# A change to a kernel

A Trainium2 kernel in raw Bass. Each change is traced through the code before it is run; then its result is given, and at the end why.

## The inputs

From the reference program:

~~~python
D_MODEL = 1024
BATCH = 1
SEQ = 512
DEPTH = 1
CHUNK = 128
RET_HEADS = 4
RET_DK = 128
RET_DV = 256
RET_QK_W = RET_HEADS * RET_DK
RET_V_W = RET_HEADS * RET_DV
SGU_GROUPS = 4
SGU_W = 1024
SGU_GW = SGU_W // SGU_GROUPS
D_FF = 2816
CONV_W = 3
ROPE_BASE = 10000.0
EPS = 1e-6
IN_SPLITS = (RET_QK_W, RET_QK_W, RET_V_W, RET_V_W, SGU_W, SGU_W, D_MODEL, D_MODEL)
IN_W = sum(IN_SPLITS)
HEAD_DIM = 64
A_HEADS = 8
A_KV_HEADS = 2
IDX_HEADS = 8
IDX_DIM = 64
TOPK_MAX = 256
B_HEADS = 8
B_KV_HEADS = 2
WINDOW = 128
Q_BLOCK = 128
D_FF_2 = 4 * D_MODEL
ROPE_THETA = 10000.0
RMS_EPS = 1e-6
LN_EPS = 1e-6
A_Q = A_HEADS * HEAD_DIM
A_KV = A_KV_HEADS * HEAD_DIM
IDX_Q = IDX_HEADS * IDX_DIM
B_Q = B_HEADS * HEAD_DIM
B_KV = B_KV_HEADS * HEAD_DIM
SPLIT_SIZES = (A_Q, A_KV, A_KV, IDX_Q, IDX_DIM, IDX_HEADS, B_Q, B_KV, B_KV, D_MODEL, D_MODEL)
D_IN = sum(SPLIT_SIZES)
_drawn_inputs = setup_inputs
def setup_inputs(seed=0):
    out = dict(first_inputs(seed))
    for name, value in second_inputs(seed + 1).items():
        if name != "x":
            out[name + "_2"] = value
    return out
def setup_inputs(seed=0):
    import zlib
    import numpy as np
    out = dict(_drawn_inputs(seed))
    spreads = {}
    factors = {'sgu_ln_b': 3.733,
     'b_spatial': 4.121,
     'conv_b': 3.042,
     'attn_norm_w_2': 8.0,
     'idx_k_norm_w_2': 8.0,
     'idx_k_norm_b_2': 8.0,
     'sinks_2': 41.012,
     'mlp_norm_w_2': 4.093,
     'final_norm_w_2': 8.05}
    for name, (base, spread) in spreads.items():
        noise = np.random.default_rng([zlib.crc32(name.encode()), seed]).standard_normal(out[name].shape)
        drawn = base * np.exp(spread * noise) if base else spread * noise
        out[name] = __import__('jax').numpy.asarray(drawn.astype(out[name].dtype))
    for name, factor in factors.items():
        out[name] = (out[name] * factor).astype(out[name].dtype)
    return out
~~~

## The kernel

This version passes the check below. Parts that the changes do not touch are left out, as marked.

~~~python
import concourse.bass as bass
from concourse import mybir
from contextlib import ExitStack
P = 128
D = 1024
S = 512
NT = S // P
KT = D // P
RET_H, RET_DK, RET_DV = 4, 128, 256
SGU_G = 4
FF = 2816
FB = FF // P
FF2 = 4096
HD = 64
HEADS, KV_HEADS = 8, 2
TOPK = min(256, S // 4)
EPS = 1e-6
NEG = -1.0e30
LOWEST = -3.0e38
STRIP = (2 * NT - 1) * P
IN1_G = 2 * RET_H * RET_DK + RET_H * RET_DV
IN1_U = IN1_G + RET_H * RET_DV
# ... lines 23 to 31 left out
IB_W = IN2_BQ - IN2_IQ2
PAIRS = 2 * NT * HEADS
TILE = [0, 1, 2, 3, 3, 2, 1, 0]
HEAD = [0, 4, 1, 5, 2, 6, 3, 7]
GA_IN = 7
GA_PARTS = 4 * (KT - GA_IN)
PARTS = [2 + 4 * n for n in range(GA_PARTS)] + [23 + n * 11 // 13 for n in range(13)] + [34, 34, 35]
A_T_AT = [2, 3, 4, 5, 6]
def part_of(n):
    if n < GA_PARTS:
        return 0, GA_IN + n // 4, n % 4, 4
    n -= GA_PARTS
    return 1, n // 2, n % 2, 2
def attention_steps():
    steps = []
    for p in range(PAIRS // 2 + 4):
        step = []
        for kind, back in (("logits", 0), ("probs_T", 2), ("values", 3)):
            if 0 <= p - back < PAIRS // 2:
                step += [(kind, 2 * (p - back)), (kind, 2 * (p - back) + 1)]
        if p > 4 and p % 4 == 3:
            step.append(("out_T", p // 4 - 1))
        step += [("a_T", n) for n, at in enumerate(A_T_AT) if at == p]
        step += [("part", n) for n, at in enumerate(PARTS) if at == p]
        steps.append(step)
    return steps
def in_order(rank):
    return [e for step in ATTENTION for e in sorted(step, key=rank)]
def has_ticket(kind, n):
    if kind == "part":
        return part_of(n)[2] == part_of(n)[3] - 1
    return kind != "values"
ATTENTION = attention_steps()
EVENTS = [e for step in ATTENTION for e in step]
ACT_EVENTS = in_order(lambda e: 0 if e[0] == "probs_T" else 1)
DVE_EVENTS = in_order(lambda e: {"logits": 2 * (e[1] % 2), "probs_T": 1}.get(e[0], 3))
TICKETED = [e for e in EVENTS if has_ticket(*e)]
RETENTION = [("scores", 0), ("scores", 1), ("values", 0), ("scores", 2), ("values", 1),
             ("scores", 3), ("values", 2), ("values", 3)]
TICKETS = [("h1", 8), ("qkvg", 8), ("conv_cols", 1), ("spatial_T", 1), ("vg", 12), ("qk_T", 8), ("g_end", 4), ("ret", 24), ("sv", 8),
# ... lines 72 to 78 left out
UNITS = [("qkvg", 12), ("sv", 4), ("u", 4), ("a_ret", 4), ("y_ret", 4), ("a_sgu", 4), ("y_sgu", 4),
# ... lines 80 to 82 left out
def starts(parts):
    at, out = 0, {}
    for name, n in parts:
        out[name] = at
        at += n
    return out, at
T0, N_TICKETS = starts(TICKETS)
ROTATING, COLUMN_BANK, VALUES_BANK = 5, 5, 6
def banks():
    out, rotating = [], 0
    for t in range(N_TICKETS):
        n = t - T0["attention"]
        if not 0 <= n < len(TICKETED):
            out.append(t % 8)
        elif TICKETED[n][0] == "part":
            out.append(COLUMN_BANK)
        else:
            out.append(rotating % ROTATING)
            rotating += 1
    return out
BANK = banks()
TURN = [BANK[:t].count(BANK[t]) for t in range(N_TICKETS)]
U0, N_UNITS = starts(UNITS)
UNIT = 2048
GIVEN = [0, *range(U0["out1"], N_UNITS)]
JOINT = {phase: U0[phase] + n - 2 for phase, n in (("out1", 4), ("down1", FB // 2), ("out2", 4), ("down2_1", 8))}
NEXT = {"out1": "up1", "down1": "kv_iq", "out2": "up2_0"}
def slot_tables():
    slot, free = {u: u % 2 for u in range(N_UNITS)}, {u: u for u in range(N_UNITS)}
    for phase, u in JOINT.items():
        slot[u], slot[u + 1] = (phase, 0), u % 2
        free[u], free[u + 1] = u - 1, u
        if phase in NEXT:
            slot[u + 2], slot[u + 3] = (u + 1) % 2, (phase, 1)
            free[u + 2], free[u + 3], free[u + 4] = u + 1, u + 1, u + 3
    return slot, free
SLOT, FREE = slot_tables()
def raw_count(u):
    return 32 * (u // 2 + u % 2)
def hi_count(u):
    return sum((v in GIVEN) == (u in GIVEN) for v in range(u + 1))
def event(kind, n):
    return T0["attention"] + TICKETED.index((kind, n))
def column_ticket(which, c):
    return event("part", next(n for n in range(len(PARTS)) if part_of(n)[:2] == (which, c) and has_ticket("part", n)))
B_KV = [T0["b_kv_0"], T0["b_kv_0"] + 1, T0["b_kv_1"], T0["b_kv_1"] + 1]
G_B = [T0["g_b_0"], T0["g_b_1"], T0["g_b_2"]] + [T0["g_b_3"] + n for n in range(5)]
G_A = [T0["g_a"] + c for c in range(GA_IN)] + [column_ticket(0, c) for c in range(GA_IN, KT)]
Y_B = [column_ticket(1, c) for c in range(KT)]
OTB_AT = 40
HI_AT = {1: U0["y_b"], GA_PARTS + 1: U0["y_b"] + 1, GA_PARTS + 9: U0["y_a"]}
def completion_order():
    order = list(range(N_TICKETS))
    for phase, h in (("out1", "h2"), ("down1", "h3"), ("out2", "h4")):
        o, h, k = T0[phase], T0[h], T0["kv_iq"]
        after = [o, o + 1, o + 2, o + 3, o + 4, h, h + 1, o + 5, o + 6, h + 2, h + 3, o + 7]
        if phase == "down1":
            after += [k, h + 4, h + 5, k + 1, h + 6, h + 7, k + 2, k + 3]
        for n, t in enumerate(after):
            order[t] = o + n
    return order
ORDER = completion_order()
class Count:
    def __init__(self, engine, sem):
        self.engine, self.sem, self.n = engine, sem, 0
    def up(self, instruction):
        instruction.then_inc(self.sem, 1)
        self.n += 1
    def wait(self):
        if self.n:
            self.engine.wait_ge(self.sem, self.n)
    def take(self, n=1):
        self.n += n
        self.engine.wait_ge(self.sem, self.n)
def two_blocks(nc: bass.Bass, a, out: bass.AP):
    f32 = mybir.dt.float32
    f32r = mybir.dt.float32r
    ALU = mybir.AluOpType
    ACT = mybir.ActivationFunctionType
    ctx = ExitStack()
    with ctx:
        BASE = (nc.sbuf_base + 31) // 32 * 32
        KB = 1024
        def at(name, shape, offset, dt=f32):
            return nc.alloc_sbuf_tensor_at(name, shape, dt, offset=int(BASE + offset))
# ... lines 168 to 172 left out
        raw = at("raw", [P, 2, UNIT], 48 * KB)
# ... lines 174 to 182 left out
        cells = at("cells", [P, 208], small0 + 3776)
        A = small0 + 3776 + 832
# ... lines 185 to 190 left out
        lg = cells[:, 24:32]
        nm = cells[:, 32:48].rearrange("p (t h) -> p t h", t=2)
        rs = cells[:, 48:64].rearrange("p (t h) -> p t h", t=2)
        ri = cells[:, 64:80].rearrange("p (t h) -> p t h", t=2)
        sink_e = cells[:, 80:96].rearrange("p (t h) -> p t h", t=2)
        zero = cells[:, 176:177]
        gm = [cells[:, 96 + 8 * n:104 + 8 * n] for n in range(8)]
# ... lines 198 to 231 left out
        B2 = ib0 + 4 * NT * IB_W
# ... lines 233 to 235 left out
        oTb = at("oTb", [P, NT, S], B2)
# ... lines 237 to 246 left out
        probs_T = at("probs_T", [P, 4, S], B2 + 40 * KB)
        rope_u = at("rope_u", [P, 2, S], B2 + 40 * KB)
        above = at("above", [P, S], B2 + 40 * KB)
        equal = at("equal", [P, S], B2 + 42 * KB)
        upto = at("upto", [P, S], B2 + 44 * KB)
        o2 = at("o2", [P, 2, S], B2 + 48 * KB)
        ik2 = at("ik2", [P, NT, 2, HD], B2 + 50 * KB)
        ik_gain = at("ik_gain", [P, 2, HD], B2 + 52 * KB)
        ik_stat = at("ik_stat", [P, 64], B2 + int(52.5 * KB))
# ... lines 256 to 263 left out
        oTa_hi = at("oTa_hi", [P, NT, S], 32 * KB, f32r)
        oTa_lo = at("oTa_lo", [P, NT, S], 40 * KB, f32r)
# ... lines 266 to 274 left out
        def slot_of(u):
            s = SLOT[u]
            return (w_hi[:, s, :], w_lo[:, s, :]) if s in (0, 1) else [tile[:, :] for tile in spare[s]]
        ps = ctx.enter_context(nc.psum_tensor("ps", [P, 8, S], f32))
        def sem(name):
            return ctx.enter_context(nc.semaphore(name))
# ... lines 281 to 283 left out
        raw_loaded = [sem(f"raw_loaded{s}") for s in range(2)]
        unit_hi = sem("unit_hi")
        hi_given = sem("hi_given")
        unit_split = sem("unit_split")
# ... lines 288 to 296 left out
        evacuated = [sem(f"evacuated{b}") for b in range(8)]
# ... lines 298 to 332 left out
        probs_made = sem("probs_made")
        sigmoids_made = sem("sigmoids_made")
        sinks_arg = sem("sinks_arg")
        sinks_exp = sem("sinks_exp")
        o2_made = sem("o2_made")
        values_made = sem("values_made")
        squared = sem("squared")
        f2_hi_made = sem("f2_hi_made")
        f2_made = sem("f2_made")
        out_made = sem("out_made")
        stored = sem("stored")
        def bank(t):
            return ps[:, BANK[t], :]
        def await_psum(engine, t, i=0):
            engine.wait_ge(psum_ready, i * 8 + (ORDER[t] + 1))
        def await_evacuated(engine, t, i=0):
            engine.wait_ge(evacuated[BANK[t]], i + (TURN[t] + 1))
        block = ctx.enter_context(nc.Block())
        @block.sync
        def _(sp):
            def load(u, src, k, i=0, per=0):
                if u >= 2 or per:
                    sp.wait_ge(unit_split, i * (2 * per) + 2 * (u - 1))
                if len(src.shape) == 4:
                    dst = raw[:, u % 2, :].rearrange("p (k h n) -> p k h n", k=k, h=2)
                    parts = [(dst[:, :, h, :], src[:, :, h, :]) for h in range(2)]
                else:
                    dst = raw[:, u % 2, 0:k * src.shape[2]].rearrange("p (k n) -> p k n", k=k)
                    parts = [(dst[:, h:h + k // 2, :], src[:, h:h + k // 2, :]) for h in (0, k // 2)]
                for h, (part, of) in enumerate(parts):
                    sp.dma_start(part, of).then_inc(raw_loaded[u % 2] if u or per else first_loaded[h], 16)
            def load_x(t):
                sp.dma_start(x[:, t, :], a["x"][0, t * P:(t + 1) * P, :]).then_inc(x_loaded[t], 16)
            load_x(0)
            load_x(1)
            def rows(name):
                return a[name].rearrange("(k p) n -> p k n", p=P)
            def wide(name, c, n=512):
                w = rows(name)
                return [w[:, h * 4:h * 4 + 4, c:c + n] for h in range(2)]
# ... lines 373 to 379 left out
            for src, dst in ((a["rope1"], rope1), (a["distance"], distance), (a["rope2"], rope2), (a["band"], band)):
                sp.dma_start(dst[:], src).then_inc(tables_loaded, 16)
            sp.dma_start(lg, a["ret_decay_logit"].rearrange("a h -> (a h)").partition_broadcast(P)).then_inc(
                tables_loaded, 16)
            sp.dma_start(sink, a["sinks"][0, :].partition_broadcast(P)).then_inc(tables_loaded, 16)
            sp.dma_start(spatial[:, :, :], a["w_spatial"].rearrange("g p q -> p g q")).then_inc(tables_loaded, 16)
            sp.dma_start(conv_rows[:, 0:3, :], a["conv_w"].rearrange("t (j c) -> j t c", c=P)).then_inc(
                tables_loaded, 16)
            sp.dma_start(conv_rows[:, 3, :], a["conv_b"].rearrange("(j c) -> j c", c=P)).then_inc(tables_loaded, 16)
            for h, src in enumerate(wide("w_in", 512)):
                load(u + 2 + h, src, 4)
# ... lines 391 to 397 left out
            def narrow(phase, name, c, n=4):
                for j in range(n):
                    load(U0[phase] + j, rows(name)[:, :, c + j * 256:c + j * 256 + 256], KT)
# ... lines 401 to 405 left out
            def long(phase, name, n, row0=0):
                w = rows(name)
                with sp.Fori(0, n // 2) as i:
                    for j in range(2):
                        load(U0[phase] + j, w[:, bass.ds(i * 4 + (row0 + 2 * j), 2), :], 2, i, 2)
                if n % 2:
                    load(U0[phase] + n - 1, w[:, row0 + 2 * n - 2:row0 + 2 * n, :], 2)
# ... lines 413 to 419 left out
            def load_wide2(phase, c, n=512):
                for h, src in enumerate(wide("w_in2", c, n)):
                    load(U0[phase] + h, src, 4)
# ... lines 423 to 428 left out
            narrow("g_a", "w_in2", IN2_GA)
            for phase, name in (("y_b", "w_branch_b"), ("y_a", "w_branch_a")):
                for j in range(2):
                    load(U0[phase] + j, rows(name)[:, :, j * 512:j * 512 + 512], 4)
            long("out2", "w_out2", 4)
            w_up2 = rows("w_up2")
            for half in range(2):
# ... lines 436 to 440 left out
            for t in range(NT - 1):
                sp.wait_ge(out_made, t + 1)
                sp.dma_start(out[0, t * P:(t + 1) * P, :], out_rows[:, t, :]).then_inc(stored, 16)
            sp.wait_ge(out_made, NT)
            sp.dma_start(out[0, S - P:S, 0:D // 2], out_rows[:, NT - 1, 0:D // 2]).then_inc(stored, 16)
            sp.wait_ge(stored, 16 * (NT + 1))
        @block.gpsimd
        def _(pool):
            def split(u, i=0, n=UNIT):
# ... lines 450 to 452 left out
                if not given:
                    pool.wait_ge(raw_loaded[s], i * 32 + raw_count(u))
                    if u >= 2:
                        pool.wait_ge(unit_started, i * 2 + FREE[u])
# ... lines 457 to 459 left out
                for half in range(2):
                    c = slice(half * n // 2, (half + 1) * n // 2)
                    nc.gpsimd.tensor_tensor(lo[:, c], raw[:, s, c], hi[:, c].bitcast(f32),
                                            ALU.subtract).then_inc(unit_split, 1)
            def split_all(u, end):
                if u % 2:
                    split(u)
                    u += 1
                with pool.Fori(0, (end - u) // 2) as i:
                    for s in range(2):
                        split(u + s, i)
                if (end - u) % 2:
                    split(end - 1)
            nc.gpsimd.memset(zero, 0.0).then_inc(zero_set, 1)
            pool.wait_ge(zero_set, 1)
            pool.wait_ge(hi_given, 1)
            pool.wait_ge(unit_split, 1)
            half = slice(UNIT // 2, UNIT)
            nc.gpsimd.tensor_tensor(w_lo[:, 0, half], raw[:, 0, half], w_hi[:, 0, half].bitcast(f32),
                                    ALU.subtract).then_inc(unit_split, 1)
            split(1)
            split_all(2, U0["out1"])
# ... lines 482 to 493 left out
        def _(pe):
            h_in = Count(pe, h_made)
            def claim(t, i=0):
                if TURN[t]:
                    pe.wait_ge(evacuated[BANK[t]], i + TURN[t])
            def three(dst, a_hi, a_lo, b_hi, b_lo, start, stop):
                first = nc.tensor.matmul(dst, a_hi, b_hi, start=start, stop=False)
                nc.tensor.matmul(dst, a_hi, b_lo, start=False, stop=False)
                return first, nc.tensor.matmul(dst, a_lo, b_hi, start=False, stop=stop)
            def weights(u, k, n, i=0, per=0, wait=True):
                if wait:
                    pe.wait_ge(unit_split, i * (2 * per) + 2 * (u + 1))
                pair = slot_of(u + per)
                return [w[:, 0:k * n].rearrange("p (k n) -> p k n", k=k) for w in pair]
# ... lines 508 to 526 left out
            def column(u, t, k, n, c, r_hi, r_lo, i=0, per=0, ready=None):
                hi, lo = weights(u, k, n, i, per, wait=c == 0)
                claim(t, i)
                for kk in range(k):
                    if ready:
                        ready(kk)
                    cc = slice(c * P, (c + 1) * P)
                    first, last = three(bank(t), hi[:, kk, cc], lo[:, kk, cc], r_hi[:, kk, :],
                                        r_lo[:, kk, :], kk == 0, kk == k - 1)
                    if c == 0 and kk == 0:
                        first.then_inc(unit_started, 1)
                last.then_inc(psum_ready, 1)
            def unit_T(u, t, k, n, r_hi, r_lo, i=0, per=0, ready=None):
                for c in range(n // P):
                    column(u, t + c, k, n, c, r_hi, r_lo, i, per, None if c else ready)
# ... lines 542 to 607 left out
            def long(phase, n, l_hi, l_lo, ready, after=None):
                for j in range(n - 2):
                    unit_L(U0[phase] + j, T0[phase], 2 * j, l_hi, l_lo, j == 0, False, ready)
                if phase in JOINT:
                    last_two_L(U0[phase] + n - 2, T0[phase], 2 * n - 4, l_hi, l_lo, ready, after)
                else:
                    for j in range(n - 2, n):
                        unit_L(U0[phase] + j, T0[phase], 2 * j, l_hi, l_lo, False, j == n - 1, ready)
            def transposes(t, blocks, width=P):
                claim(t)
                for n, src in enumerate(blocks):
                    k = src.shape[0]
                    last = nc.tensor.transpose(ps[:, BANK[t], n * width:n * width + width], src, ident[0:k, 0:k])
                last.then_inc(psum_ready, 1)
            def h_transposes(phase, tt):
                h_in.take()
                for half in range(2):
                    transposes(T0[phase] + 2 * tt + half,
                               [h_rows[:, 4 * half + n, tt * P:(tt + 1) * P] for n in range(4)])
            def warm(t, n):
                for _ in range(n):
                    nc.tensor.matmul(bank(t), idle[:, 0:P], idle[:, P:P + S], start=True, stop=True)
            def await_h(phase, tt):
                for half in range(2):
                    await_evacuated(pe, T0[phase] + 2 * tt + half)
            def narrow(phase, r_hi, r_lo, ready=None):
                for j in range(4):
                    unit_T(U0[phase] + j, T0[phase] + 2 * j, KT, 256, r_hi, r_lo, ready=ready if j == 0 else None)
            def wide(phase, n=512):
                for h in range(2):
                    unit_N(U0[phase] + h, T0[phase], 4, n, 4 * h, h == 0, h == 1)
            def table_transposes():
                pe.wait_ge(tables_loaded, 16 * 9)
                transposes(T0["conv_cols"], [conv_rows[:, n, :] for n in range(4)], 2 * FB)
                transposes(T0["spatial_T"], [spatial[:, g, :] for g in range(SGU_G)])
# ... lines 643 to 725 left out
            def head_pairs(src, tt, t):
                transposes(t, [src[:, tt, r * P:(r + 1) * P] for r in range(4)])
            def await_tickets(base, n):
                for t in range(base, base + n):
                    await_evacuated(pe, t)
            def index_scores(tt):
                n = (tt + 1) * P
                for h in range(HEADS):
                    t = T0[f"index{tt}"] + h
                    claim(t)
                    r = slice(HD * (h % 2), HD * (h % 2) + HD)
                    nc.tensor.matmul(ps[:, BANK[t], 0:n], qT_a[r, h // 2, tt * P:(tt + 1) * P], kT_a[r, 0:n],
                                     start=True, stop=True).then_inc(psum_ready, 1)
            def gb_column(c):
                column(U0["g_b"] + c // 2, G_B[c], KT, 256, c % 2, hT_hi, hT_lo)
# ... lines 741 to 782 left out
            def column_part(n):
# ... lines 784 to 799 left out
                if part == parts - 1:
                    last.then_inc(psum_ready, 1)
            def swa_value(kb, g):
                return bkv[:, kb, P + g * HD:P + (g + 1) * HD]
            def dsa_value(kb, g):
                return kn[:, kb, P + g * HD:P + (g + 1) * HD]
            await_tickets(T0["b_T"], 5)
            for kind, s in EVENTS:
# ... lines 808 to 817 left out
                    continue
                if kind == "out_T":
                    t = event("out_T", s)
                    pe.wait_ge(o2_made, s + 1)
                    transposes(t, [o2[:, s % 2, n * P:(n + 1) * P] for n in range(4)])
                    continue
                turn, h = s // HEADS, HEAD[s % HEADS]
                branch, tt = turn // NT, TILE[turn]
                k0 = 0 if branch else max(tt - 1, 0)
                nk = tt + 1 - k0
                if kind == "logits":
                    t = event("logits", s)
                    q, k = (qT_a, kT_a) if branch else (qT_b, kT_b)
                    if branch and s == NT * HEADS:
                        for n in range(5):
                            await_evacuated(pe, event("a_T", n))
                    claim(t)
                    r = slice(HD * (h // 4), HD * (h // 4) + HD)
                    nc.tensor.matmul(ps[:, BANK[t], 0:nk * P], q[r, h % 4, tt * P:(tt + 1) * P],
                                     k[r, k0 * P:(tt + 1) * P], start=True, stop=True).then_inc(psum_ready, 1)
                elif kind == "probs_T":
                    pe.wait_ge(probs_made, s + 1)
                    transposes(event("probs_T", s), [probs[:, s % 4, n * P:(n + 1) * P] for n in range(nk)])
                else:
                    value = dsa_value if branch else swa_value
                    b = VALUES_BANK + turn % 2
                    if s % HEADS == 0 and turn < 2:
                        await_evacuated(pe, max(t for t in range(T0["attention"]) if BANK[t] == b))
                    elif s % HEADS == 0:
                        pe.wait_ge(o2_made, turn - 1)
                    await_evacuated(pe, event("probs_T", s))
                    for n in range(nk):
                        last = nc.tensor.matmul(ps[:, b, h * HD:(h + 1) * HD], probs_T[:, s % 4, n * P:(n + 1) * P],
                                                value(k0 + n, h // 4), start=n == 0, stop=n == nk - 1)
                    last.then_inc(values_made, 1)
            for turn in range(NT, 2 * NT):
                await_evacuated(pe, event("out_T", turn))
            for j in range(2):
                unit_T(U0["y_a"] + j, T0["y_a"] + 4 * j, 4, 512, oTa_hi, oTa_lo)
            long("out2", 4, m2_hi, m2_lo, ready=lambda k: pe.wait_ge(lo_made, 2 * KT + NT + k + 1), after="h4")
            for half in range(2):
                t, u = T0[f"up2_{half}"], U0[f"up2_{half}"]
# ... lines 860 to 863 left out
                long(f"down2_{half}", 8, f2_hi, f2_lo,
                     ready=lambda k, half=half: pe.wait_ge(f2_made, 16 * half + k + 1))
        FIRST_ACT = [("B", 0), ("B", 1), ("W", 0), ("W", 1), ("C", 0), ("B", 2), ("B", 3), ("C", 1), ("C", 2), ("C", 3)]
        FIRST_DVE = [("B", 0), ("W", 0), ("C", 0), ("B", 1), ("B", 2), ("C", 1), ("B", 3), ("C", 2), ("C", 3)]
        STEPS = [("A", 0), ("B", 0), ("A", 1), ("C", 0), ("B", 1), ("A", 2), ("C", 1), ("B", 2),
                 ("A", 3), ("C", 2), ("B", 3), ("C", 3)]
        @block.scalar
        def _(act):
# ... lines 872 to 875 left out
            hot_in = Count(act, hot)
            def evacuate(t, dst, func, src=None):
                await_psum(act, t)
                nc.scalar.activation(dst, bank(t) if src is None else src, func).then_inc(evacuated[BANK[t]], 1)
            def give_hi(u, i=0, per=0, started=False, n=UNIT):
                s = u % 2
                act.wait_ge(raw_loaded[s], i * (16 * per) + raw_count(u))
                if started:
                    act.wait_ge(unit_started, FREE[u])
                nc.scalar.activation(slot_of(u)[0][:, 0:n], raw[:, s, 0:n], ACT.Copy).then_inc(hi_given, 1)
            def load_gain(n, src):
                act.dma_start(gain[:, n, :], src.partition_broadcast(P)).then_inc(gains_loaded, 16)
            def boundary(kind, tin, tout):
                step.up(nc.scalar.activation(sq[:, 1:2], eps, ACT.Sqrt))
                for which, tt in FIRST_ACT if kind == "none" else STEPS:
                    tok = slice(tt * P, (tt + 1) * P)
                    rms_out.wait()
                    if which == "A" and kind == "norm":
                        b = BANK[tin + 2 * tt]
                        await_psum(act, tin + 2 * tt + 1)
                        step.up(nc.scalar.activation(h_added[:, :, tok],
                                                     ps[:, b:b + 2, :].rearrange("p b (k n) -> p (b k) n", k=4),
# ... lines 898 to 901 left out
                    elif which == "W":
                        half = slice(tt * UNIT // 2, (tt + 1) * UNIT // 2)
                        act.wait_ge(first_loaded[tt], 16)
                        nc.scalar.activation(w_hi[:, 0, half], raw[:, 0, half], ACT.Copy).then_inc(
                            hi_given if tt else first_hi, 1)
                    elif which == "B" and tout is None and tt == NT - 1:
# ... lines 908 to 944 left out
            def decay_exp(h):
                act.wait_ge(decay_arg, h + 1)
                nc.scalar.activation(decay[:, h % 2, :], decay[:, h % 2, :], ACT.Exp).then_inc(decay_made, 1)
# ... lines 948 to 1050 left out
            def evacuate_pairs(t, dst):
                evacuate(t, dst.rearrange("p (r g d) -> p g r d", r=4, g=2), ACT.Copy,
                         bank(t).rearrange("p (g r d) -> p g r d", g=2, r=4))
            def evacuate_T(base, dst):
                for tt in range(NT):
                    evacuate(base + tt, dst[:, :, tt * P:(tt + 1) * P], ACT.Copy,
                             bank(base + tt).rearrange("p (r n) -> p r n", r=4))
            def index_positive(tt):
                n = (tt + 1) * P
                for h in range(HEADS):
                    s = (tt - 1) * HEADS + h
                    t = T0[f"index{tt}"] + h
                    await_psum(act, t)
                    if s >= HEADS:
                        act.wait_ge(hot, 2 * KT + s - HEADS + 1)
                    nc.scalar.activation(relu[:, h, 0:n], ps[:, BANK[t], 0:n],
                                         ACT.Relu).then_inc(evacuated[BANK[t]], 1)
            def evacuate_bkv(tt):
                evacuate(B_KV[tt], bkv[:, tt, :], ACT.Copy, ps[:, BANK[B_KV[tt]], 0:2 * P])
            def gate_b(c):
                evacuate(G_B[c], sig_b[:, c, :], ACT.Sigmoid)
# ... lines 1072 to 1113 left out
            give_hi(U0["g_a"] + 1, started=True)
            act.wait_ge(hot, 2 * KT + (NT - 1) * HEADS)
            for c in range(GA_IN):
                evacuate(G_A[c], sig_a[:, c, :], ACT.Sigmoid)
                if c in (1, 3):
                    give_hi(U0["g_a"] + c // 2 + 2, started=True)
            for kind, s in ACT_EVENTS:
                if kind == "logits":
                    turn, h = s // HEADS, HEAD[s % HEADS]
                    nk = TILE[turn] + 1 if turn >= NT else min(TILE[turn] + 1, 2)
                    if s % HEADS == 0 and turn >= 2:
                        act.wait_ge(o2_made, turn - 1)
                    await_evacuated(act, event("logits", s))
                    nc.scalar.activation(probs[:, s % 4, 0:nk * P], probs[:, s % 4, 0:nk * P], ACT.Exp,
                                         bias=nm[:, turn % 2, h:h + 1], scale=-1.0,
                                         accum_out=rs[:, turn % 2, h:h + 1]).then_inc(probs_made, 1)
                    if s % HEADS == HEADS - 1 and turn < NT:
                        act.wait_ge(sinks_arg, turn + 1)
                        nc.scalar.activation(sink_e[:, turn % 2, :], sink_e[:, turn % 2, :],
                                             ACT.Exp).then_inc(sinks_exp, 1)
                    k = s - OTB_AT
                    if k == 0:
                        await_evacuated(act, event("out_T", NT - 1))
                    if 0 <= k < NT:
                        hi_out.up(nc.scalar.activation(oTb_hi[:, k, :], oTb[:, k, :], ACT.Copy))
                elif kind == "probs_T" and s % 2:
                    turn = s // HEADS
                    nk = TILE[turn] + 1 if turn >= NT else min(TILE[turn] + 1, 2)
                    t = event("probs_T", s)
                    if s >= 4:
                        act.wait_ge(values_made, s - 3)
                    evacuate(t, probs_T[:, s % 4, 0:nk * P], ACT.Copy, ps[:, BANK[t], 0:nk * P])
                elif kind == "out_T":
                    t = event("out_T", s)
                    view = bank(t).rearrange("p (k n) -> p k n", k=4)
                    tok = slice(TILE[s] * P, (TILE[s] + 1) * P)
                    if s < NT:
                        evacuate(t, oTb[:, :, tok], ACT.Copy, view)
                    else:
                        await_psum(act, t)
                        hi_out.up(nc.scalar.activation(oTa_hi[:, :, tok], view, ACT.Copy))
                elif kind == "a_T":
                    t = event("a_T", s)
                    if s < NT:
# ... lines 1158 to 1167 left out
            give_hi(U0["y_a"] + 1, started=True)
            await_evacuated(act, event("logits", PAIRS - 1))
            load_gain(0, a["mlp_norm"])
            load_gain(1, a["final_norm"])
# ... lines 1172 to 1183 left out
            for half in range(2):
                for i in range(2):
                    for j in range(8):
# ... lines 1187 to 1190 left out
                        nc.scalar.activation(f2_hi[:, bass.ds(i * 8 + j, 1), :], f2_t[:, j % 4:j % 4 + 1, :],
                                             ACT.Copy).then_inc(f2_hi_made, 1)
                        u = U0[f"up2_{half}"] + 4 * i + j // 2 + 2
                        if j % 2 and u != U0["up2_0"] + 2:
# ... lines 1195 to 1202 left out
        def _(dve):
# ... lines 1204 to 1209 left out
            V = nc.vector
# ... lines 1211 to 1278 left out
            def low(u, n=UNIT):
                hi, lo = slot_of(u)
                dve.wait_ge(hi_given, hi_count(u))
                for c in (slice(0, n // 2), slice(n // 2, n)):
                    V.tensor_tensor(lo[:, c], raw[:, u % 2, c], hi[:, c].bitcast(f32),
                                    ALU.subtract).then_inc(unit_split, 1)
# ... lines 1285 to 1340 left out
            def decay_args(h):
                if h:
                    dve.wait_ge(decay_arg, h)
                step.up(V.tensor_scalar(decay[:, h % 2, :], distance[:, :], 0.0, lg[:, h:h + 1], ALU.max, ALU.mult))
                step.up(V.tensor_scalar(decay[:, 2, :], distance[:, :], 0.0, gm[0][:, 4 + h:5 + h], ALU.min, ALU.mult))
                step.wait()
                V.tensor_tensor(decay[:, h % 2, :], decay[:, h % 2, :], decay[:, 2, :], ALU.add).then_inc(decay_arg, 1)
# ... lines 1348 to 1416 left out
            def y_low(c):
                hi_in.take()
                lo_out.up(V.tensor_tensor(yT_lo[:, c, :], uT[:, c, :], yT_hi[:, c, :].bitcast(f32), ALU.subtract))
# ... lines 1420 to 1433 left out
            def gate(t, gates, g_ticket, c):
                await_psum(dve, t)
                await_evacuated(dve, g_ticket)
                V.tensor_tensor(gates[:, c, :], bank(t), gates[:, c, :], ALU.mult).then_inc(evacuated[BANK[t]], 1)
            def gate_and_merge(base, gates, other, merged, g_tickets, hi, lo, other_tickets, late=None):
                def low(c):
                    hi_in.take()
                    lo_out.up(V.tensor_tensor(lo[:, c, :], merged[:, c, :], hi[:, c, :].bitcast(f32), ALU.subtract))
# ... lines 1442 to 1451 left out
            def columns(phase):
                return [T0[phase] + c for c in range(KT)]
# ... lines 1454 to 1583 left out
            for kind, s in DVE_EVENTS:
                turn, h = s // HEADS, HEAD[s % HEADS]
                if kind == "logits":
# ... lines 1587 to 1593 left out
                    if s >= 4:
                        await_psum(dve, event("probs_T", s - 4))
                    await_psum(dve, t)
                    V.tensor_tensor_reduce(out=probs[:, s % 4, 0:nk * P], in0=ps[:, BANK[t], 0:nk * P], in1=added,
                                           scale=-(HD ** -0.5), scalar=least, op0=ALU.add, op1=ALU.min,
                                           accum_out=nm[:, turn % 2, h:h + 1]).then_inc(evacuated[BANK[t]], 1)
                    if s % HEADS == HEADS - 1 and not branch:
                        await_evacuated(dve, t)
                        V.tensor_tensor(sink_e[:, turn % 2, :], nm[:, turn % 2, :], sink, ALU.add).then_inc(sinks_arg, 1)
                    k = s - OTB_AT - 1
                    if 0 <= k < NT:
# ... lines 1605 to 1607 left out
                elif kind == "probs_T" and s % 2 == 0:
                    nk = TILE[turn] + 1 if turn >= NT else min(TILE[turn] + 1, 2)
                    t = event("probs_T", s)
                    if s >= 4:
                        dve.wait_ge(values_made, s - 3)
                    await_psum(dve, t)
                    V.tensor_copy(probs_T[:, s % 4, 0:nk * P], ps[:, BANK[t], 0:nk * P]).then_inc(evacuated[BANK[t]], 1)
                elif kind == "values" and s % HEADS == HEADS - 1:
                    b = turn % 2
                    if turn < NT:
                        dve.wait_ge(sinks_exp, turn + 1)
                        dve.wait_ge(probs_made, s + 1)
                        step.up(V.tensor_tensor(rs[:, b, :], rs[:, b, :], sink_e[:, b, :], ALU.add))
                        step.wait()
                    dve.wait_ge(probs_made, s + 1)
                    step.up(V.reciprocal(ri[:, b, :], rs[:, b, :]))
                    if turn >= 2:
                        await_psum(dve, event("out_T", turn - 2))
                    dve.wait_ge(values_made, s + 1)
                    step.wait()
                    V.tensor_tensor(o2[:, b, :].rearrange("p (h d) -> p h d", h=HEADS),
                                    ps[:, VALUES_BANK + b, :].rearrange("p (h d) -> p h d", h=HEADS),
                                    ri[:, b, :, None].broadcast_to([P, HEADS, HD]), ALU.mult).then_inc(o2_made, 1)
                elif kind == "out_T" and s >= NT:
                    t = event("out_T", s)
                    hi_in.take()
                    dst = (slice(None), slice(None), slice(TILE[s] * P, (TILE[s] + 1) * P))
                    V.tensor_tensor(oTa_lo[dst], bank(t).rearrange("p (k n) -> p k n", k=4),
                                    oTa_hi[dst].bitcast(f32), ALU.subtract).then_inc(evacuated[BANK[t]], 1)
                elif kind == "part" and has_ticket("part", s) and part_of(s)[0] == 1:
                    c = part_of(s)[1]
                    gate(Y_B[c], sig_b, G_B[c], c)
# ... lines 1640 to 1644 left out
            for half in range(2):
                with dve.Fori(0, 2) as i:
                    for j in range(8):
                        t = T0[f"up2_{half}"] + j
                        await_psum(dve, t, i)
                        if j:
                            dve.wait_ge(f2_made, i * 8 + (16 * half + j))
                        V.tensor_scalar(f2_t[:, j % 4, :], bank(t), 0.0, None, ALU.max).then_inc(evacuated[BANK[t]], 1)
                        dve.wait_ge(f2_hi_made, i * 8 + (16 * half + j + 1))
                        at_ = bass.ds(i * 8 + j, 1)
                        V.tensor_tensor(f2_lo[:, at_, :], f2_t[:, j % 4:j % 4 + 1, :], f2_hi[:, at_, :].bitcast(f32),
                                        ALU.subtract).then_inc(f2_made, 1)
                if half == 0:
                    for k in range(8):
                        t = T0["down2_0"] + k
                        cc = slice(k % 2 * 512, k % 2 * 512 + 512)
                        await_psum(dve, t)
                        V.tensor_tensor(x[:, k // 2, cc], bank(t), x[:, k // 2, cc],
                                        ALU.add).then_inc(evacuated[BANK[t]], 1)
            boundary("plain", T0["down2_1"], None, None, 1)
_INS = {"x": "x", "g_pre_mix": "g_pre_mix", "w_in": "w_in", "ret_decay_logit": "ret_decay_logit",
# ... lines 1666 to 1673 left out
_LAYERED = {"attn_norm", "w_in2", "ik_norm_w", "ik_norm_b", "w_branch_a", "w_branch_b", "w_out2",
            "mlp_norm", "w_up2", "w_down2"}
def _tables(np):
    def rope(half):
        inv = (1.0 / (10000.0 ** (np.arange(half, dtype=np.float64) / half))).astype(np.float32)
        ang = np.arange(S, dtype=np.float32)[:, None] * inv[None, :]
        c, s = np.cos(ang.astype(np.float64)), np.sin(ang.astype(np.float64))
        t = np.stack([c, -s, s], axis=1).astype(np.float32)
        return np.ascontiguousarray(t.reshape(NT, P, 3, half).transpose(1, 0, 2, 3))
    q, k = np.arange(P)[:, None], np.arange(P)[None, :]
    band = np.concatenate([np.where(k > q, 0.0, NEG), np.where(k <= q, 0.0, NEG)], axis=1)
    distance = np.arange(STRIP)[None, :] - (NT - 1) * P - np.arange(P)[:, None]
    return {"rope1": rope(RET_DK // 2), "rope2": rope(HD // 2), "band": band.astype(np.float32),
            "distance": distance.astype(np.float32), "ident": np.eye(P, dtype=np.float32)}
def kernel(**inputs):
# ... lines 1689 to 1694 left out
    def declare(name, array):
        arrays[f"in_{name}"] = array
        a[name] = nc.dram_tensor(f"in_{name}", array.shape, _mybir.dt.from_np(array.dtype),
                                 kind="ExternalInput").ap()
# ... lines 1699 to 1704 left out
    out = nc.dram_tensor("out", (1, S, D), _mybir.dt.float32, kind="ExternalOutput").ap()
# ... lines 1706 to 1709 left out
~~~

## The check

Each version is built for the chip and then run in the instruction-level simulator with its race detector on. The run must end, and the outputs must be finite and agree with the reference within bounds. A version can fail by a data race, a semaphore race, a deadlock, NaN or inf, wrong values, a read of memory that it has not written, or a refusal by the build. The simulator fills memory that was never written with NaN and refuses most reads of bytes that still belong to an earlier tile. The race detector takes semaphore waits and drains, with what follows from them, as order. Queue order serves between TensorE's matmuls and transposes, except in the row-tile case below; on another engine it does not order a compute instruction's write after an earlier compute instruction's read, whatever the distance. It also counts as data races, when nothing orders them, two engines on one PSUM bank and 32-partition quadrant, reads included; two matmuls from different row tiles of one tiling mode into one bank and quadrant; and two Pool instructions in which different Q7 cores both read or both write the same 16 partitions, the cores being counted from each operand's start partition. A wait on an engine's compute instruction covers its earlier compute instructions. Most reads of SBUF or PSUM bytes last written under another tensor's name are refused, padding included.

## Change 1, to the kernel above

~~~diff
--- before.py
+++ after.py
@@ -49,8 +49,12 @@
         for kind, back in (("logits", 0), ("probs_T", 2), ("values", 3)):
             if 0 <= p - back < PAIRS // 2:
                 step += [(kind, 2 * (p - back)), (kind, 2 * (p - back) + 1)]
-        if p > 4 and p % 4 == 3:
+        if p > 4 and p % 4 == 1:
+            step.append(("sums", p // 4 - 1))
+        if p > 4 and p % 4 == 2:
             step.append(("out_T", p // 4 - 1))
+        if p > 4 * NT + 4 and p % 4 == 3:
+            step.append(("o_split", p // 4 - 1))
         step += [("a_T", n) for n, at in enumerate(A_T_AT) if at == p]
         step += [("part", n) for n, at in enumerate(PARTS) if at == p]
         steps.append(step)
@@ -60,10 +64,10 @@
 def has_ticket(kind, n):
     if kind == "part":
         return part_of(n)[2] == part_of(n)[3] - 1
-    return kind != "values"
+    return kind not in ("values", "sums", "o_split")
 ATTENTION = attention_steps()
 EVENTS = [e for step in ATTENTION for e in step]
-ACT_EVENTS = in_order(lambda e: 0 if e[0] == "probs_T" else 1)
+ACT_EVENTS = in_order(lambda e: 0 if e[0] in ("probs_T", "o_split") else 1)
 DVE_EVENTS = in_order(lambda e: {"logits": 2 * (e[1] % 2), "probs_T": 1}.get(e[0], 3))
 TICKETED = [e for e in EVENTS if has_ticket(*e)]
 RETENTION = [("scores", 0), ("scores", 1), ("values", 0), ("scores", 2), ("values", 1),
@@ -191,7 +195,6 @@
         lg = cells[:, 24:32]
         nm = cells[:, 32:48].rearrange("p (t h) -> p t h", t=2)
         rs = cells[:, 48:64].rearrange("p (t h) -> p t h", t=2)
-        ri = cells[:, 64:80].rearrange("p (t h) -> p t h", t=2)
         sink_e = cells[:, 80:96].rearrange("p (t h) -> p t h", t=2)
         zero = cells[:, 176:177]
         gm = [cells[:, 96 + 8 * n:104 + 8 * n] for n in range(8)]
@@ -249,7 +252,7 @@
         above = at("above", [P, S], B2 + 40 * KB)
         equal = at("equal", [P, S], B2 + 42 * KB)
         upto = at("upto", [P, S], B2 + 44 * KB)
-        o2 = at("o2", [P, 2, S], B2 + 48 * KB)
+        wide_ri = at("wide_ri", [P, 2, S], B2 + 48 * KB)
         ik2 = at("ik2", [P, NT, 2, HD], B2 + 50 * KB)
         ik_gain = at("ik_gain", [P, 2, HD], B2 + 52 * KB)
         ik_stat = at("ik_stat", [P, 64], B2 + int(52.5 * KB))
@@ -334,8 +337,10 @@
         sigmoids_made = sem("sigmoids_made")
         sinks_arg = sem("sinks_arg")
         sinks_exp = sem("sinks_exp")
-        o2_made = sem("o2_made")
-        values_made = sem("values_made")
+        ri_made = sem("ri_made")
+        o_made = sem("o_made")
+        oTa_made = sem("oTa_made")
+        values_made = [sem(f"values_made{g}") for g in range(KV_HEADS)]
         squared = sem("squared")
         f2_hi_made = sem("f2_hi_made")
         f2_made = sem("f2_made")
@@ -361,6 +366,12 @@
                     parts = [(dst[:, h:h + k // 2, :], src[:, h:h + k // 2, :]) for h in (0, k // 2)]
                 for h, (part, of) in enumerate(parts):
                     sp.dma_start(part, of).then_inc(raw_loaded[u % 2] if u or per else first_loaded[h], 16)
+            def load_heads(u, src):
+                sp.wait_ge(unit_split, 2 * (u - 1))
+                dst = raw[:, u % 2, :].rearrange("p (k n) -> p k n", k=4)
+                for g in range(KV_HEADS):
+                    of = src[g * 4 * HD:(g + 1) * 4 * HD, :].rearrange("(k p) n -> p k n", p=HD)
+                    sp.dma_start(dst[g * HD:(g + 1) * HD, :, :], of).then_inc(raw_loaded[u % 2], 16)
             def load_x(t):
                 sp.dma_start(x[:, t, :], a["x"][0, t * P:(t + 1) * P, :]).then_inc(x_loaded[t], 16)
             load_x(0)
@@ -429,7 +440,7 @@
             narrow("g_a", "w_in2", IN2_GA)
             for phase, name in (("y_b", "w_branch_b"), ("y_a", "w_branch_a")):
                 for j in range(2):
-                    load(U0[phase] + j, rows(name)[:, :, j * 512:j * 512 + 512], 4)
+                    load_heads(U0[phase] + j, a[name][:, j * 512:j * 512 + 512])
             long("out2", "w_out2", 4)
             w_up2 = rows("w_up2")
             for half in range(2):
@@ -818,8 +829,10 @@
                     continue
                 if kind == "out_T":
                     t = event("out_T", s)
-                    pe.wait_ge(o2_made, s + 1)
-                    transposes(t, [o2[:, s % 2, n * P:(n + 1) * P] for n in range(4)])
+                    pe.wait_ge(ri_made, s + 1)
+                    transposes(t, [wide_ri[:, s % 2, n * P:(n + 1) * P] for n in range(4)])
+                    continue
+                if kind in ("sums", "o_split"):
                     continue
                 turn, h = s // HEADS, HEAD[s % HEADS]
                 branch, tt = turn // NT, TILE[turn]
@@ -838,20 +851,24 @@
                 elif kind == "probs_T":
                     pe.wait_ge(probs_made, s + 1)
                     transposes(event("probs_T", s), [probs[:, s % 4, n * P:(n + 1) * P] for n in range(nk)])
-                else:
+                elif s % 2 == 0:
                     value = dsa_value if branch else swa_value
                     b = VALUES_BANK + turn % 2
                     if s % HEADS == 0 and turn < 2:
                         await_evacuated(pe, max(t for t in range(T0["attention"]) if BANK[t] == b))
                     elif s % HEADS == 0:
-                        pe.wait_ge(o2_made, turn - 1)
-                    await_evacuated(pe, event("probs_T", s))
+                        pe.wait_ge(o_made, turn - 1)
+                    for g in range(KV_HEADS):
+                        await_evacuated(pe, event("probs_T", s + g))
+                    col = slice(h % 4 * P, (h % 4 + 1) * P)
                     for n in range(nk):
-                        last = nc.tensor.matmul(ps[:, b, h * HD:(h + 1) * HD], probs_T[:, s % 4, n * P:(n + 1) * P],
-                                                value(k0 + n, h // 4), start=n == 0, stop=n == nk - 1)
-                    last.then_inc(values_made, 1)
-            for turn in range(NT, 2 * NT):
-                await_evacuated(pe, event("out_T", turn))
+                        for g in range(KV_HEADS):
+                            last = nc.tensor.matmul(ps[g * HD:(g + 1) * HD, b, col], value(k0 + n, g),
+                                                    probs_T[:, (s + g) % 4, n * P:(n + 1) * P],
+                                                    start=n == 0, stop=n == nk - 1)
+                            if n == nk - 1:
+                                last.then_inc(values_made[g], 1)
+            pe.wait_ge(oTa_made, NT)
             for j in range(2):
                 unit_T(U0["y_a"] + j, T0["y_a"] + 4 * j, 4, 512, oTa_hi, oTa_lo)
             long("out2", 4, m2_hi, m2_lo, ready=lambda k: pe.wait_ge(lo_made, 2 * KT + NT + k + 1), after="h4")
@@ -1122,7 +1139,7 @@
                     turn, h = s // HEADS, HEAD[s % HEADS]
                     nk = TILE[turn] + 1 if turn >= NT else min(TILE[turn] + 1, 2)
                     if s % HEADS == 0 and turn >= 2:
-                        act.wait_ge(o2_made, turn - 1)
+                        act.wait_ge(ri_made, turn - 1)
                     await_evacuated(act, event("logits", s))
                     nc.scalar.activation(probs[:, s % 4, 0:nk * P], probs[:, s % 4, 0:nk * P], ACT.Exp,
                                          bias=nm[:, turn % 2, h:h + 1], scale=-1.0,
@@ -1133,7 +1150,7 @@
                                              ACT.Exp).then_inc(sinks_exp, 1)
                     k = s - OTB_AT
                     if k == 0:
-                        await_evacuated(act, event("out_T", NT - 1))
+                        act.wait_ge(o_made, NT)
                     if 0 <= k < NT:
                         hi_out.up(nc.scalar.activation(oTb_hi[:, k, :], oTb[:, k, :], ACT.Copy))
                 elif kind == "probs_T" and s % 2:
@@ -1141,17 +1158,12 @@
                     nk = TILE[turn] + 1 if turn >= NT else min(TILE[turn] + 1, 2)
                     t = event("probs_T", s)
                     if s >= 4:
-                        act.wait_ge(values_made, s - 3)
+                        act.wait_ge(values_made[1], s // 2 - 1)
                     evacuate(t, probs_T[:, s % 4, 0:nk * P], ACT.Copy, ps[:, BANK[t], 0:nk * P])
-                elif kind == "out_T":
-                    t = event("out_T", s)
-                    view = bank(t).rearrange("p (k n) -> p k n", k=4)
+                elif kind == "o_split":
                     tok = slice(TILE[s] * P, (TILE[s] + 1) * P)
-                    if s < NT:
-                        evacuate(t, oTb[:, :, tok], ACT.Copy, view)
-                    else:
-                        await_psum(act, t)
-                        hi_out.up(nc.scalar.activation(oTa_hi[:, :, tok], view, ACT.Copy))
+                    act.wait_ge(o_made, s + 1)
+                    hi_out.up(nc.scalar.activation(oTa_hi[:, :, tok], oTb[:, :, tok], ACT.Copy))
                 elif kind == "a_T":
                     t = event("a_T", s)
                     if s < NT:
@@ -1609,31 +1621,34 @@
                     nk = TILE[turn] + 1 if turn >= NT else min(TILE[turn] + 1, 2)
                     t = event("probs_T", s)
                     if s >= 4:
-                        dve.wait_ge(values_made, s - 3)
+                        dve.wait_ge(values_made[0], s // 2 - 1)
                     await_psum(dve, t)
                     V.tensor_copy(probs_T[:, s % 4, 0:nk * P], ps[:, BANK[t], 0:nk * P]).then_inc(evacuated[BANK[t]], 1)
-                elif kind == "values" and s % HEADS == HEADS - 1:
-                    b = turn % 2
-                    if turn < NT:
-                        dve.wait_ge(sinks_exp, turn + 1)
-                        dve.wait_ge(probs_made, s + 1)
+                elif kind == "sums":
+                    b = s % 2
+                    dve.wait_ge(probs_made, HEADS * (s + 1))
+                    if s < NT:
+                        dve.wait_ge(sinks_exp, s + 1)
                         step.up(V.tensor_tensor(rs[:, b, :], rs[:, b, :], sink_e[:, b, :], ALU.add))
                         step.wait()
-                    dve.wait_ge(probs_made, s + 1)
-                    step.up(V.reciprocal(ri[:, b, :], rs[:, b, :]))
-                    if turn >= 2:
-                        await_psum(dve, event("out_T", turn - 2))
-                    dve.wait_ge(values_made, s + 1)
-                    step.wait()
-                    V.tensor_tensor(o2[:, b, :].rearrange("p (h d) -> p h d", h=HEADS),
-                                    ps[:, VALUES_BANK + b, :].rearrange("p (h d) -> p h d", h=HEADS),
-                                    ri[:, b, :, None].broadcast_to([P, HEADS, HD]), ALU.mult).then_inc(o2_made, 1)
-                elif kind == "out_T" and s >= NT:
+                    if s >= 2:
+                        await_psum(dve, event("out_T", s - 2))
+                    V.reciprocal(wide_ri[:, b, :].rearrange("p (j g d) -> p j g d", j=4, g=KV_HEADS),
+                                 rs[:, b, :].rearrange("p (g j) -> p j g", g=KV_HEADS)[:, :, :, None].broadcast_to(
+                                     [P, 4, KV_HEADS, HD])).then_inc(ri_made, 1)
+                elif kind == "out_T":
                     t = event("out_T", s)
+                    for g in range(KV_HEADS):
+                        dve.wait_ge(values_made[g], 4 * s + 4)
+                    await_psum(dve, t)
+                    V.tensor_tensor(oTb[:, :, TILE[s] * P:(TILE[s] + 1) * P],
+                                    ps[:, VALUES_BANK + s % 2, :].rearrange("p (k n) -> p k n", k=4),
+                                    bank(t).rearrange("p (k n) -> p k n", k=4), ALU.mult).then_inc(o_made, 1).then_inc(evacuated[BANK[t]], 1)
+                elif kind == "o_split":
+                    dst = (slice(None), slice(None), slice(TILE[s] * P, (TILE[s] + 1) * P))
                     hi_in.take()
-                    dst = (slice(None), slice(None), slice(TILE[s] * P, (TILE[s] + 1) * P))
-                    V.tensor_tensor(oTa_lo[dst], bank(t).rearrange("p (k n) -> p k n", k=4),
-                                    oTa_hi[dst].bitcast(f32), ALU.subtract).then_inc(evacuated[BANK[t]], 1)
+                    V.tensor_tensor(oTa_lo[dst], oTb[dst], oTa_hi[dst].bitcast(f32),
+                                    ALU.subtract).then_inc(oTa_made, 1)
                 elif kind == "part" and has_ticket("part", s) and part_of(s)[0] == 1:
                     c = part_of(s)[1]
                     gate(Y_B[c], sig_b, G_B[c], c)
~~~

### Trace

1. Hunks in diff order.
 - Schedule: new events `sums` (p%4==1), `out_T` (moved to p%4==2) and `o_split` (p%4==3, p>20). `has_ticket` and the ACT rank follow.
 - `ri` and `o2` go; `wide_ri` [P,2,S] takes the bytes at B2+48 KB.
 - Semaphores `ri_made`, `o_made`, `oTa_made` and `values_made[2]`.
 - `load_heads` replaces `load` for y_b and y_a.
 - PE: `out_T` transposes `wide_ri`. Values are computed transposed, as two 64-partition outputs in banks 6/7.
 - ACT: waits on `ri_made` and `o_made`; `o_split` writes `oTa_hi` from `oTb`.
 - DVE: `sums`, then an `out_T` multiply into `oTb`, then `o_split` into `oTa_lo`.

2. Are all events generated? PAIRS = 64, so p runs 0..35. `sums` falls at p=5,9,..,33, s=0..7. `out_T` falls at p=6,..,34, s=0..7. `o_split` falls at p=23,27,31,35, s=4..7. Turn 0's last logits are at p=3 and its last values (6,7) at p=6, before `out_T` 0 in the same step. Turn 7's values end at p=34, before `out_T` 7. The counts agree.

3. Does the layout match? `wide_ri` column j*128+g*64+d holds the reciprocal for head 4g+j. Transposing block j puts it on partition g*64+d with tokens along the free dimension. The values output is `ps[g*HD:(g+1)*HD, b, col]` with col = h%4 blocks. HEAD gives h=0..3 at even s and h+4 at s+1, matching `probs_T[:, (s + g) % 4, ...]`. `load_heads` puts weight row g*256+k*64+p on partition g*64+p, block k. The layouts agree, and each load still adds 32 to `raw_loaded`.

4. Do the two interleaved accumulation groups damage each other? Outputs are partitions 0-63 and 64-127, so the quadrants are disjoint. The Trainium skill's PSUM page says groups in different quadrants of one bank are independent. Contraction uses all 128 rows, so only the column tile differs. Column groups in one quadrant run one after another, so a later `start` clears bits of finished sums only.

5. Is there a deadlock? For turn 0, `sums` waits for `probs_made` 8 and `sinks_exp` 1, both from p=3. PE `out_T` waits for `ri_made` 1 from p=5. DVE `out_T` waits for 4 on each `values_made`, which PE issues earlier in p=6. At turn 2, PE values wait for `o_made` 1, from p=6. ACT exponentials at s=16 (p=8) wait for `ri_made` 1. At the end PE waits for `oTa_made` 4, from p=35. No cycle appears.

6. Buffer reuse. For `probs_T` at s=4, DVE needs `values_made[0]` 1 and ACT needs `values_made[1]` 1, which are the readers of slots 0 and 1. `wide_ri` half b is rewritten after `await_psum(dve, event("out_T", s - 2))`, its reader. `rs` is rewritten by ACT after `ri_made` turn-1. The values bank is rewritten after `o_made` turn-1, and that instruction is its only reader. After attention, the wait on `oTa_made` covers the last DVE reads of banks 6 and 7. These close.

7. Are the operands of the new multiply legal? It has `ps[:, VALUES_BANK + s % 2, :]` and `bank(t)`, both PSUM tensor inputs. The Trainium skill's PSUM page states that a VectorE instruction may take at most one tensor input from PSUM, and that the second is otherwise read as zeros with no error. On the chip `oTb` would therefore be zero. This is a definite breach on every schedule; whether it appears as a refusal or as wrong values depends on the builder and simulator, which the printed lines do not show.

8. `oTb` now serves both branches. Who still reads branch b's data when `out_T` 4 writes? The ACT split reads `oTb[:, k, :]` at s=40..43. The DVE low split has `k = s - OTB_AT - 1`, thus s=41..44; its body (lines 1605 to 1607) is left out, but its place after the ACT high split indicates a read of `oTb[:, k, :]`. The k=3 read is at s=44, p=22. DVE `out_T` 4 is also at p=22, with rank 3 after rank 0, and writes `oTb[:, :, 384:512]` (TILE[4]=3), overlapping block 3.

9. What orders that write after the k=3 read? Queue order on DVE does not, by the check.
 - `ri_made` 5, through PE `out_T` 4, covers DVE up to `sums` 4 at p=21: k=0,1,2 only.
 - `values_made` 20 comes from s=38, whose PE waits are the evacuations of `probs_T` 38 and 39, made at p=21.
 - PE claims in p=22, with five rotating banks: logits 45 needs logits 42's evacuation, `probs_T` 40 needs logits 43's, `probs_T` 41 needs `probs_T` 38's, `out_T` 4 needs `probs_T` 39's. All precede the k=3 read.
 - `probs_made` 42 covers exponentials of p=20.
 - DVE waits in between (`values_made[0]` 19, `probs_T` 40 and 41 in PSUM) reach no later DVE instruction.
 
 The former code had ACT write `oTa_hi` straight from PSUM, so `oTb` was never rewritten. The write-after-read is open.

10. Do ACT's reads of `oTb` also race? The k=3 high split is followed by the DVE low split, which would take `hi_in`; that covers ACT. Later `oTb` tiles are read by ACT and DVE in disjoint token ranges, so `o_split` itself is ordered by `o_made` and `hi_in`.

11. Weighing. The trace finds two faults: the double PSUM operand, and the unordered rewrite of `oTb` at p=22 against DVE's own k=3 read. The skill describes the first as silent, which would show only in the final values. The second would be reported by the race detector during the run. A data race is forecast, with a refusal over the two PSUM inputs as the nearest alternative.

Verdict before the run: it fails with a data race (chance of passing: 14 in 100).

### Result

The version was refused by the build.

~~~text
AssertionError: tensor_tensor: in0 and in1 cannot both be in PSUM; an instruction reads at most one non-scalar input from PSUM (copy one to SBUF first)
  line 1721, in kernel: two_blocks(nc, a, out)
  line 1214, in two_blocks: @block.vector
  line 1644, in _: V.tensor_tensor(oTb[:, :, TILE[s] * P:(TILE[s] + 1) * P],
~~~

## Trying a fix

Step 7 found this fault: in0 of the message is `ps[:, VALUES_BANK + s % 2, :]` and in1 is `bank(t)`, both in PSUM. Steps 8 and 9 found a second: the rewrite of `oTb` from `out_T` 4 on has no order after the k=3 read.

~~~diff
--- before.py
+++ after.py
@@ -1161,4 +1161,10 @@
                         act.wait_ge(values_made[1], s // 2 - 1)
                     evacuate(t, probs_T[:, s % 4, 0:nk * P], ACT.Copy, ps[:, BANK[t], 0:nk * P])
+                elif kind == "out_T":
+                    t = event("out_T", s)
+                    tok = slice(TILE[s] * P, (TILE[s] + 1) * P)
+                    if s == NT:
+                        act.wait_ge(lo_made, 2 * KT + NT)
+                    evacuate(t, oTb[:, :, tok], ACT.Copy, bank(t).rearrange("p (k n) -> p k n", k=4))
                 elif kind == "o_split":
                     tok = slice(TILE[s] * P, (TILE[s] + 1) * P)
@@ -1641,8 +1647,8 @@
                     for g in range(KV_HEADS):
                         dve.wait_ge(values_made[g], 4 * s + 4)
-                    await_psum(dve, t)
-                    V.tensor_tensor(oTb[:, :, TILE[s] * P:(TILE[s] + 1) * P],
-                                    ps[:, VALUES_BANK + s % 2, :].rearrange("p (k n) -> p k n", k=4),
-                                    bank(t).rearrange("p (k n) -> p k n", k=4), ALU.mult).then_inc(o_made, 1).then_inc(evacuated[BANK[t]], 1)
+                    await_evacuated(dve, t)
+                    tok = slice(TILE[s] * P, (TILE[s] + 1) * P)
+                    V.tensor_tensor(oTb[:, :, tok], ps[:, VALUES_BANK + s % 2, :].rearrange("p (k n) -> p k n", k=4),
+                                    oTb[:, :, tok], ALU.mult).then_inc(o_made, 1)
                 elif kind == "o_split":
                     dst = (slice(None), slice(None), slice(TILE[s] * P, (TILE[s] + 1) * P))
~~~

ScalarE copies the transposed reciprocals into `oTb`, so the multiply has one PSUM input and works in place. For `out_T` 4 the copy waits for `lo_made` at `2 * KT + NT`, the count PE's `out2` wait implies for the four low splits; that this covers k=3 rests on left-out lines. The copy needs no later VectorE event, so no cycle appears. The main risk is a left-out tensor on the bytes of `oTb`, now used until p=35. Chance of passing: 66 in 100.

The patched version passed the check.

The run confirms that one PSUM input is accepted and that the in-place multiply gives right values; the patched version was not run on a chip. It cures the fault. The `lo_made` wait, a guess at left-out lines, is redundant: ScalarE's wait for logits 45 precedes this copy. The cause's "from `out_T` 4 on" is too wide: later rewrites were already ordered. No run showed a race.

## Why change 1 failed

A VectorE instruction may take one tensor input from PSUM. The message gives the rule, and the Trainium skill's PSUM page gives the same limit. Before the change the multiply paired the PSUM values with `ri` in `cells`, and the `oTa_lo` subtract paired its bank with `oTa_hi`: one PSUM input each.

On a chip. The build refuses this version, so no program exists and nothing reaches a chip.

The trace in hindsight. Step 7 quoted the right operands and the right limit, then left open whether a refusal or wrong values would follow. Step 11 made the error of rank: it took the skill's "no error" on the chip to mean that the breach would show only in the final values, and put a race, which needs a run, ahead of an operand breach certain on every schedule. The check lists a refusal by the build among the failures, and the build precedes any run.

The second fault, in steps 8 and 9, was not run alone. Its bank arithmetic recounts correctly, but the body of the low split is unprinted, so the race in the failing version is only likely.

The patched version closes it even without the wait on `lo_made`. ScalarE handles logits 45 before `out_T` 4, and `await_evacuated(act, event("logits", s))` there waits on a VectorE instruction issued after the k=3 read. ScalarE's copy, the first rewrite of those bytes, comes after that wait, and the VectorE multiply follows it through `await_evacuated(dve, t)`.

To carry over. When a change moves a VectorE operand from SBUF to PSUM, count the tensor inputs that lie in PSUM. Two of them in one `tensor_tensor` are refused at build, so this ranks ahead of any race that needs a run.
